# A change to a kernel

A Trainium2 kernel in Tile for eight cores. Each change is traced through the code before it is run; then its result is given, and at the end why.

## The reference

~~~python
import math
import jax, jax.numpy as jnp
from jax import lax
import numpy as np
D_MODEL = 1024
BATCH = 1
SEQ = 2048
DEPTH = 1
EXPAND = 2
D_MIX = EXPAND * D_MODEL
D_CONV = D_MIX // 2
D_LRU = D_MIX - D_CONV
N_CONV_HEADS = 8
N_LRU_HEADS = 16
LRU_HEAD_DIM = D_LRU // N_LRU_HEADS
SHORT_CONV_WIDTH = 3
LRU_CONV_WIDTH = 4
RG_LRU_C = 8.0
RMS_EPS = 1e-6
IN_COLS = 4 * D_CONV + 2 * D_LRU
kernel_name = "hymba_shortconv_rglru_hybrid"
def rms_norm(x, g):
    xf = x.astype(jnp.float32)
    xf = xf * lax.rsqrt(jnp.mean(xf * xf, axis=-1, keepdims=True) + RMS_EPS)
    return xf.astype(x.dtype) * g
def headwise_rms_norm(y, n_heads, g):
    b, s, d = y.shape
    yh = y.reshape(b, s, n_heads, d // n_heads).astype(jnp.float32)
    yh = yh * lax.rsqrt(jnp.mean(yh * yh, axis=-1, keepdims=True) + RMS_EPS)
    return yh.reshape(b, s, d).astype(y.dtype) * g
def causal_depthwise_conv(u, w):
    k_width = w.shape[0]
    s = u.shape[1]
    up = jnp.pad(u, ((0, 0), (k_width - 1, 0), (0, 0)))
    out = up[:, 0:s, :] * w[0]
    for k in range(1, k_width):
        out = out + up[:, k:k + s, :] * w[k]
    return out
def short_conv_mixer(b_gate, c_gate, x_in, conv_w):
    return b_gate * causal_depthwise_conv(c_gate * x_in, conv_w)
def _lru_combine(left, right):
    a1, b1 = left
    a2, b2 = right
    return a1 * a2, a2 * b1 + b2
def rg_lru_mixer(x_in, conv_w, conv_b, w_a, b_a, w_i, b_i, lam):
    bsz, s, d = x_in.shape
    u = causal_depthwise_conv(x_in, conv_w) + conv_b
    uh = u.reshape(bsz, s, N_LRU_HEADS, LRU_HEAD_DIM)
    r = jax.nn.sigmoid(jnp.einsum('bshd,hde->bshe', uh, w_a).reshape(bsz, s, d) + b_a)
    i = jax.nn.sigmoid(jnp.einsum('bshd,hde->bshe', uh, w_i).reshape(bsz, s, d) + b_i)
    log_a = RG_LRU_C * r.astype(jnp.float32) * jax.nn.log_sigmoid(lam.astype(jnp.float32))
    a = jnp.exp(log_a)
    mult = jnp.sqrt(-jnp.expm1(2.0 * log_a))
    drive = mult * (i * u).astype(jnp.float32)
    _, h = lax.associative_scan(_lru_combine, (a, drive), axis=1)
    return h.astype(x_in.dtype)
def setup_float32(seed: int = 0) -> dict:
    key = jax.random.key(0)
    ks = jax.random.split(key, 16)
    f32 = jnp.float32
    x = jax.random.normal(ks[0], (BATCH, SEQ, D_MODEL), f32)
    ln_g = 1.0 + 0.02 * jax.random.normal(ks[1], (D_MODEL,), f32)
    w_in = jax.random.normal(ks[2], (D_MODEL, IN_COLS), f32) * D_MODEL ** -0.5
    conv_w = jax.random.normal(ks[3], (SHORT_CONV_WIDTH, D_CONV), f32) * SHORT_CONV_WIDTH ** -0.5
    lru_conv_w = jax.random.normal(ks[4], (LRU_CONV_WIDTH, D_LRU), f32) * LRU_CONV_WIDTH ** -0.5
    lru_conv_b = 0.02 * jax.random.normal(ks[5], (D_LRU,), f32)
    w_a = jax.random.normal(ks[6], (N_LRU_HEADS, LRU_HEAD_DIM, LRU_HEAD_DIM), f32) * LRU_HEAD_DIM ** -0.5
    b_a = 0.02 * jax.random.normal(ks[7], (D_LRU,), f32)
    w_i = jax.random.normal(ks[8], (N_LRU_HEADS, LRU_HEAD_DIM, LRU_HEAD_DIM), f32) * LRU_HEAD_DIM ** -0.5
    b_i = 0.02 * jax.random.normal(ks[9], (D_LRU,), f32)
    a_init = jax.random.uniform(ks[10], (D_LRU,), f32, minval=0.9, maxval=0.999)
    lam = jnp.log(a_init) - jnp.log1p(-a_init)
    conv_out_g = 1.0 + 0.02 * jax.random.normal(ks[11], (D_CONV,), f32)
    lru_out_g = 1.0 + 0.02 * jax.random.normal(ks[12], (D_LRU,), f32)
    w_out = jax.random.normal(ks[13], (D_MIX, D_MODEL), f32) * D_MIX ** -0.5
    final_g = 1.0 + 0.02 * jax.random.normal(ks[14], (D_MODEL,), f32)
    return {"x": x, "ln_g": ln_g, "w_in": w_in, "conv_w": conv_w,
            "lru_conv_w": lru_conv_w, "lru_conv_b": lru_conv_b,
            "w_a": w_a, "b_a": b_a, "w_i": w_i, "b_i": b_i, "lam": lam,
            "conv_out_g": conv_out_g, "lru_out_g": lru_out_g,
            "w_out": w_out, "final_g": final_g}
def reference_float32(x, ln_g, w_in, conv_w, lru_conv_w, lru_conv_b, w_a, b_a, w_i, b_i,
              lam, conv_out_g, lru_out_g, w_out, final_g):
    h = x
    for _ in range(DEPTH):
        xn = rms_norm(h, ln_g)
        proj = jnp.einsum('bsd,de->bse', xn, w_in)
        splits = [D_CONV, 2 * D_CONV, 3 * D_CONV, 4 * D_CONV, 4 * D_CONV + D_LRU]
        b_gate, c_gate, x_conv, g_conv, x_lru, g_lru = jnp.split(proj, splits, axis=-1)
        y_conv = short_conv_mixer(b_gate, c_gate, x_conv, conv_w)
        y_conv = headwise_rms_norm(y_conv, N_CONV_HEADS, conv_out_g) * jax.nn.silu(g_conv)
        y_lru = rg_lru_mixer(x_lru, lru_conv_w, lru_conv_b, w_a, b_a, w_i, b_i, lam)
        y_lru = headwise_rms_norm(y_lru, N_LRU_HEADS, lru_out_g) * jax.nn.silu(g_lru)
        y = jnp.concatenate([y_conv, y_lru], axis=-1)
        h = h + jnp.einsum('bse,ed->bsd', y, w_out)
    return rms_norm(h, final_g)
_drawn_inputs = setup_float32
def setup_float32(seed=0):
    import zlib
    import numpy as np
    out = dict(_drawn_inputs(seed))
    spreads = {}
    factors = {'ln_g': 2.87,
     'b_a': 8.0,
     'b_i': 8.0,
     'conv_out_g': 32.34,
     'lru_out_g': 32.691,
     'final_g': 8.26,
     'lru_conv_b': 3.058}
    for name, (base, spread) in spreads.items():
        noise = np.random.default_rng([zlib.crc32(name.encode()), seed]).standard_normal(out[name].shape)
        drawn = base * np.exp(spread * noise) if base else spread * noise
        out[name] = __import__('jax').numpy.asarray(drawn.astype(out[name].dtype))
    for name, factor in factors.items():
        out[name] = (out[name] * factor).astype(out[name].dtype)
    return out
def setup_inputs():
    return {k: jnp.asarray(v).astype(jnp.bfloat16) for k, v in setup_float32(0).items()}
def reference(**inputs):
    out = reference_float32(**{k: v.astype(jnp.float32) for k, v in inputs.items()})
    return jax.tree.map(lambda v: v.astype(jnp.bfloat16), out)
~~~

## The kernel

This version passes the check below.

~~~python
from contextlib import ExitStack
import ml_dtypes
import numpy as np
import concourse.bass as bass
from concourse import mybir
from concourse.libnrt import PhysicalAddress, get_dma_mask_from_physical, logical_to_physical_core_id
ACT = mybir.ActivationFunctionType
ALU = mybir.AluOpType
AX = mybir.AxisListType
BF = mybir.dt.bfloat16
F32 = mybir.dt.float32
NLE = "natural_log_exp_and_others"
SILU = "silu_and_others"
ALL8 = [list(range(8))]
def input_shard_spec():
    return {"x": (None, ("core_a", "core_b", "hbm"), None)}
def constants():
    ca = np.zeros((128, 384), np.float32)
    ca[:, :128] = np.eye(128)
    ca[:, 128:256] = 1.0 / 128
    for h in range(2):
        ca[h * 64:h * 64 + 64, 256 + h * 64:320 + h * 64] = 1.0 / 64
    ct = np.zeros((8, 32), np.float32)
    for r in range(8):
        for i in range(8):
            ct[r, i] = 1.0 if (0 < i < r) else 0.0
            ct[r, 8 + i] = 0.0 if (i < r or i == 0) else 1.0
            ct[r, 16 + i] = 1.0 if i < r else 0.0
            ct[r, 24 + i] = 1.0 if i == r - 1 else 0.0
    return ca.astype(ml_dtypes.bfloat16), ct
def kernel(tc, ins, outs):
    nc = tc.nc
    pe, dve, act, pl, sp = nc.tensor, nc.vector, nc.scalar, nc.gpsimd, nc.sync
    ca, ct = constants()
    ca_d = nc.inline_tensor(ca, name="const_a")
    ct_d = nc.inline_tensor(ct, name="const_t")
    x2 = ins["x"].rearrange("b s d -> (b s) d")
    out2 = outs[0].rearrange("b s d -> (b s) d")
    w_in, w_out = ins["w_in"], ins["w_out"]
    with ExitStack() as st:
        st.enter_context(tc.manual_schedule(engines={mybir.EngineType.PE, mybir.EngineType.Activation, mybir.EngineType.Pool,
                                                    mybir.EngineType.SP}))
        P = st.enter_context(tc.sbuf_pool(name="P", bufs=1))
        R = st.enter_context(tc.sbuf_pool(name="R", bufs=2))
        PS = st.enter_context(tc.psum_pool(name="PS", bufs=6))
        PG = st.enter_context(tc.psum_pool(name="PG", bufs=2))
        def T(name, shape, dt=BF, tag=None):
            return P.tile(shape, dt, name=name, tag=tag or name)
        def psum(name, dt=F32, n=512):
            return PS.tile([128, n], dt, name=name, tag="ps")
        def psg(name):
            return PG.tile([128, 512], F32, name=name, tag="pg")
        xt = [T(f"x{i}", [128, 1024]) for i in range(2)]
        cat = T("cat", [128, 384])
        lgr = T("lgr", [8, 128])
        rows = T("rows", [104, 128])
        sp.dma_start(out=xt[0][:], in_=x2[0:128, :])
        act.dma_start(out=xt[1][:], in_=x2[128:256, :])
        sp.dma_start(out=cat[:], in_=ca_d[:, :])
        act.dma_start(out=lgr[:], in_=ins["ln_g"].rearrange("(j p) -> j p", p=128))
        off = {}
        r0 = 0
        for nm, n in (("lam", 8), ("lru_conv_w", 32), ("lru_conv_b", 8), ("b_a", 8), ("b_i", 8), ("conv_w", 24),
                      ("conv_out_g", 8), ("lru_out_g", 8)):
            src = ins[nm]
            src = src.rearrange("k (j p) -> (k j) p", p=128) if len(src.shape) == 2 else src.rearrange("(j p) -> j p", p=128)
            pl.dma_start(out=rows[r0:r0 + n, :], in_=src)
            off[nm] = r0
            r0 += n
        wgc = T("wgc", [128, 4, 8, 256], tag="big0")
        wxl = T("wxl", [128, 4, 8, 256], tag="big1")
        wgl = T("wgl", [128, 4, 8, 256])
        wc1 = T("wc1", [128, 2, 8, 512])
        wcv = [[T(f"wc{q}{i}", [128, 8, 512]) for i in range(2)] if q != 1 else [wc1[:, 0], wc1[:, 1]] for q in range(3)]
        loads = []
        def after(ins, other):
            tc.add_manual_dep(ins.ins, other.ins.name,
                              mybir.DependencyInfo(mybir.DependencyClass.Sync, mybir.DependencyReason.DATA))
        def big_load(out, in_):
            ins = sp.dma_start(out=out, in_=in_)
            if len(loads) >= 3:
                after(ins, loads[-3])
            loads.append(ins)
        def wload(t, col, n):
            big_load(t, w_in[:, col:col + n].rearrange("(k p) c -> p k c", p=128))
        for p in range(4):
            wload(wgc[:, p], 3072 + 256 * p, 256)
        pid = sp.partition_id()
        tab = T("tab", [128, 32], F32)
        wload(wxl[:, 0], 4096, 256)
        sp.dma_start(out=tab[:], in_=ct_d[bass.ds(pid, 1), :].squeeze(0).partition_broadcast(128))
        wag = T("wag", [128, 8, 128])
        wig = T("wig", [128, 8, 128])
        zz = T("zz", [128, 512], tag="m1")
        dve.memset(zz[:], 0.0)
        dve.memset(wag[:].bitcast(mybir.dt.uint32), 0)
        dve.memset(wig[:].bitcast(mybir.dt.uint32), 0)
        for s in range(2):
            for w, t in (("w_a", wag), ("w_i", wig)):
                sp.dma_start(out=t[s * 64:(s + 1) * 64, :, s * 64:(s + 1) * 64],
                             in_=ins[w].rearrange("(j s) d e -> s d j e", s=2)[s])
        for p in range(1, 4):
            wload(wxl[:, p], 4096 + 256 * p, 256)
        fg = T("fg", [128, 1024])
        for i in range(2):
            for q, col in ((1, 1024), (2, 2048), (0, 0)):
                for c in range(2):
                    wload(wcv[q][i][:, :, 256 * c:256 * c + 256], col + 512 * i + 256 * c, 256)
        for p in range(4):
            wload(wgl[:, p], 5120 + 256 * p, 256)
        woa = T("woa", [128, 2, 4, 1024], tag="big0")
        wo = [woa[:, 0], woa[:, 1]] + [T(f"wo{i}", [128, 4, 1024])[:] for i in (2, 3)]
        def wo_load(i):
            for c in range(2):
                r = i * 512 + c * 256
                big_load(wo[i][:, 2 * c:2 * c + 2, :], w_out[r:r + 256, :].rearrange("(k p) d -> p k d", p=128))
        wo_load(0)
        wo_load(1)
        ident = cat[:, 0:128]
        act.preload_act_table_set(NLE)
        epst = T("epst", [128, 2], F32)
        dve.memset(epst[:, 0:1], 1e-6)
        dve.memset(epst[:, 1:2], 1e-18)
        warm = psg("warm")
        xT = T("xT", [128, 8, 260])
        ss = T("ss", [128, 8], F32)
        scr = T("scr", [128, 1024])
        xn = [T(f"xnn{i}", [128, 1024], tag=f"xn{i}") for i in range(2)]
        lng = T("lng", [128, 8], F32)
        def ln_stats(i):
            act.activation(scr[:, 0:512], xt[i][:, 0:512], ACT.Square, scale=1.0 / 32, accum_out=ss[:, 4 * i:4 * i + 1])
            dve.scalar_tensor_tensor(scr[:, 512:1024], xt[i][:, 512:1024], 1.0 / 1024, xt[i][:, 512:1024],
                                     ALU.mult, ALU.mult, accum_out=ss[:, 4 * i + 1:4 * i + 2])
            dve.tensor_scalar(ss[:, 4 * i + 1:4 * i + 2], ss[:, 4 * i + 1:4 * i + 2], 1e-6, None, ALU.add)
            act.activation(ss[:, 4 * i + 2:4 * i + 3], ss[:, 4 * i:4 * i + 1], ACT.Ln, bias=ss[:, 4 * i + 1:4 * i + 2])
            act.activation(ss[:, 4 * i + 3:4 * i + 4], ss[:, 4 * i + 2:4 * i + 3], ACT.Exp, scale=-0.5)
        tps = {}
        def ln_transpose(i):
            dve.tensor_scalar(xn[i][:], xt[i][:], ss[:, 4 * i + 3:4 * i + 4], None, ALU.mult)
            tp = tps[i] = PS.tile([128, 8, 128], BF, name="tp", tag="ps")
            for k in range(8):
                pe.transpose(tp[:, k, :], xn[i][:, k * 128:(k + 1) * 128], ident)
        def ln_evac(i):
            lo = 4 + i * 128
            tp = tps[i]
            for k0, k1 in ((0, 3), (3, 5)):
                dve.tensor_tensor(xT[:, k0:k1, lo:lo + 128], tp[:, k0:k1],
                                  lng[:, k0:k1].unsqueeze(2).to_broadcast([128, k1 - k0, 128]), ALU.mult)
            for k in (5, 6, 7):
                act.activation(xT[:, k, lo:lo + 128], tp[:, k, :], ACT.Copy, scale=lng[:, k:k + 1])
        def warm_up(n):
            for _ in range(n):
                pe.matmul(warm[:], lhsT=zz[:, 0:128], rhs=zz[:], start=True, stop=True)
        warm_up(9)
        ln_stats(0)
        pl0 = psg("pl0")
        pl0b = pl0[:].bitcast(BF)
        pe.transpose(pl0b[:, 0:8], lgr[:], ident[0:8, 0:8])
        dve.tensor_copy(lng[:], pl0b[:, 0:8])
        ln_stats(1)
        ln_transpose(0)
        warm_up(4)
        ln_transpose(1)
        warm_up(2)
        ln_evac(0)
        ln_evac(1)
        hx = T("hx", [128, 8, 4])
        dve.tensor_copy(hx[:], xT[:, :, 256:260])
        evh = T("evh", [128, 8, 32])
        with tc.collective(replica_groups=ALL8, shared_outs=[evh[:]], sems=1) as cc:
            inc = cc.remote_dma_broadcast_einops(evh[:], hx[:].rearrange("p k f -> p (k f)"), remote_sem=cc.sems[0],
                                                 repeat="R p f -> S p R f")
            cc.wait_inc(cc.sems[0], inc, acquire=[evh[:]])
        sgc = T("sgc", [128, 8, 256])
        gps = {}
        def g_mm(w, p, lo, n):
            for t in range(2):
                for k in range(8):
                    pe.matmul(gps[p][:, t * 256 + lo:t * 256 + lo + n], lhsT=w[:, p, k, t * 128:(t + 1) * 128],
                              rhs=xT[:, k, 4 + lo:4 + lo + n], start=(k == 0), stop=(k == 7))
        def g_silu(p, sg):
            act.activation(sg[:, 2 * p:2 * p + 2, :], gps[p][:].rearrange("p (t s) -> p t s", t=2), ACT.Silu)
        for p in range(2):
            gps[p] = psum("gps")
            g_mm(wgc, p, 0, 128)
        for p in range(2):
            g_mm(wgc, p, 128, 128)
        pp = psg("pp")
        ppb = pp[:].bitcast(BF)
        pe.transpose(ppb[:, 0:104], rows[:], ident[0:104, 0:104])
        prm = T("prm", [128, 104], F32)
        dve.tensor_copy(prm[:], ppb[:, 0:104])
        def pcol(nm, idx):
            return prm[:, off[nm] + idx:off[nm] + idx + 1]
        lam = prm[:, off["lam"]:off["lam"] + 8]
        ls = T("ls", [128, 8, 8], F32)
        L = lambda i: ls[:, i, :]
        s4 = T("s4", [128, 8], F32)
        hba = T("hba", [128, 16], F32)
        dve.tensor_scalar(L(7), lam, -1.0, None, ALU.mult)
        dve.tensor_tensor(L(0), lam, L(7), ALU.max)
        act.activation(L(1), L(0), ACT.Exp, scale=-1.0)
        dve.tensor_scalar(L(2), L(1), 1.0, None, ALU.add)
        act.activation(L(3), L(2), ACT.Ln)
        act.preload_act_table_set(SILU)
        dve.tensor_scalar(L(4), L(2), -1.0, None, ALU.add)
        dve.tensor_tensor(L(4), L(1), L(4), ALU.subtract)
        dve.reciprocal(L(5), L(2))
        dve.tensor_tensor(L(4), L(4), L(5), ALU.mult)
        dve.tensor_scalar(L(7), L(7), 0.0, None, ALU.max)
        dve.tensor_tensor(L(4), L(4), L(7), ALU.add)
        dve.tensor_tensor(L(3), L(3), L(4), ALU.add)
        dve.tensor_scalar(s4[:], L(3), -4.0, None, ALU.mult)
        dve.tensor_scalar(hba[:], prm[:, off["b_a"]:off["b_a"] + 16], 0.5, None, ALU.mult)
        for p in range(2):
            g_silu(p, sgc)
        for p in range(2, 4):
            gps[p] = psum("gps")
            g_mm(wgc, p, 0, 256)
            g_silu(p, sgc)
        for j in range(8):
            pl.tensor_scalar(sgc[:, j, :], sgc[:, j, :], pcol("conv_out_g", j), 0.0, ALU.mult, ALU.add)
        htmp = T("htmp", [128, 32, 8])
        dve.tensor_tensor(htmp[:], evh[:].rearrange("p r f -> p f r"),
                          tab[:, 24:32].unsqueeze(1).to_broadcast([128, 32, 8]), ALU.mult)
        with nc.allow_low_precision("one nonzero term"):
            dve.tensor_reduce(xT[:, :, 0:4], htmp[:].rearrange("p (k f) r -> p k f r", f=4), AX.X, ALU.add)
        la = T("la", [128, 8, 256], F32)
        t2 = T("t2", [128, 8, 256], F32)
        iu = T("iu", [128, 8, 256])
        rsum = T("rsum", [128, 8], F32)
        pxs, ubs = {}, {}
        def pe_x(j):
            pxs[j] = psum("px")
            for k in range(8):
                pe.matmul(pxs[j][:, 0:260], lhsT=wxl[:, j // 2, k, (j % 2) * 128:(j % 2 + 1) * 128], rhs=xT[:, k, :],
                          start=(k == 0), stop=(k == 7))
        def u_taps(j):
            px = pxs[j]
            u32 = R.tile([128, 256], F32, name="u32", bufs=3)
            act.activation(u32[:], px[:, 1:257], ACT.Identity, scale=pcol("lru_conv_w", j), bias=pcol("lru_conv_b", j))
            for k in (1, 2):
                dve.scalar_tensor_tensor(u32[:], px[:, 1 + k:257 + k], pcol("lru_conv_w", k * 8 + j), u32[:], ALU.mult, ALU.add)
            ubs[j] = R.tile([128, 256], BF, name="ub", bufs=3)
            dve.scalar_tensor_tensor(ubs[j][:], px[:, 4:260], pcol("lru_conv_w", 24 + j), u32[:], ALU.mult, ALU.add)
        def gates(j):
            pg = psg("pg")
            pe.matmul(pg[:, 0:256], lhsT=wag[:, j, :], rhs=ubs[j][:], start=True, stop=True)
            pe.matmul(pg[:, 256:512], lhsT=wig[:, j, :], rhs=ubs[j][:], start=True, stop=True)
            rt = R.tile([128, 256], F32, name="rt")
            act.activation(rt[:], pg[:, 0:256], ACT.Tanh, scale=0.5, bias=hba[:, j:j + 1], accum_out=rsum[:, j:j + 1])
            it = R.tile([128, 256], BF, name="it")
            act.activation(it[:], pg[:, 256:512], ACT.Tanh, scale=0.5, bias=hba[:, 8 + j:9 + j])
            pl.tensor_scalar(la[:, j, :], rt[:], s4[:, j:j + 1], s4[:, j:j + 1], ALU.mult, ALU.add)
            if j % 2 == 0:
                i1 = R.tile([128, 256], F32, name="i1", bufs=1)
                pl.tensor_scalar(i1[:], it[:], 1.0, 1.0, ALU.mult, ALU.add)
                pl.tensor_tensor(iu[:, j, :], i1[:], ubs[j][:], ALU.mult)
            else:
                dve.scalar_tensor_tensor(iu[:, j, :], it[:], 1.0, ubs[j][:], ALU.add, ALU.mult)
        cs = T("cs", [128, 8, 260])
        y_t = T("y_t", [128, 8, 256])
        sqc = T("sqc", [128, 8, 256], tag="sq")
        cvs, cxs, cxp = {}, {}, {}
        def proj(q, h, out, lo, n):
            for k in range(8):
                pe.matmul(out, lhsT=wcv[q][h // 4][:, k, (h % 4) * 128:(h % 4 + 1) * 128], rhs=xT[:, k, lo:lo + n],
                          start=(k == 0), stop=(k == 7))
        def conv_c(h):
            pc = psum("pc")
            proj(1, h, pc[:, 0:260], 0, 260)
            act.copy(cs[:, h, :], pc[:, 0:260])
        def conv_x(h):
            px = psum("pxc")
            proj(2, h, px[:, 0:260], 0, 260)
            cxs[h] = R.tile([128, 260], BF, name="cx", bufs=4)
            cxp[h] = px
        def conv_cx(h):
            px = cxp[h]
            dve.tensor_tensor(cxs[h][:], cs[:, h, :], px[:, 0:260], ALU.mult)
        def taps(h, on_pool):
            if h % 2 == 0:
                cvs[h // 2] = R.tile([128, 2, 256], F32, name="cv", bufs=2)
            cv = cvs[h // 2][:, h % 2, :]
            cx = cxs[h]
            w = [pcol("conv_w", 8 * k + h) for k in range(3)]
            if on_pool:
                tmp = R.tile([128, 256], F32, name="ctmp", bufs=1)
                pl.tensor_scalar(cv, cx[:, 2:258], w[0], 0.0, ALU.mult, ALU.add)
                for k in (1, 2):
                    pl.tensor_scalar(tmp[:], cx[:, 2 + k:258 + k], w[k], 0.0, ALU.mult, ALU.add)
                    pl.tensor_tensor(cv, cv, tmp[:], ALU.add)
            else:
                dve.tensor_scalar(cv, cx[:, 2:258], w[0], None, ALU.mult)
                for k in (1, 2):
                    dve.scalar_tensor_tensor(cv, cx[:, 2 + k:258 + k], w[k], cv, ALU.mult, ALU.add)
        def conv_b(i):
            pb = psum("pb")
            for t in range(2):
                proj(0, 2 * i + t, pb[:, t * 256:(t + 1) * 256], 4, 256)
            return pb
        def conv_y(i, pb):
            s = slice(2 * i, 2 * i + 2)
            dve.tensor_tensor(y_t[:, s, :], cvs[i][:], pb[:].rearrange("p (t s) -> p t s", t=2), ALU.mult)
            act.activation(sqc[:, s, :], y_t[:, s, :], ACT.Square)
        pe_x(0)
        pe_x(1)
        u_taps(0)
        for j in range(8):
            if j < 6:
                pe_x(j + 2)
            else:
                conv_x(j - 6)
            if j < 7:
                u_taps(j + 1)
            if j % 2 == 1 and j < 7:
                conv_c(j // 2)
            if j == 7:
                conv_c(3)
                conv_x(2)
            gates(j)
            if j == 4:
                act.activation(t2[:, 0:4, :], la[:, 0:4, :], ACT.Tanh, scale=-1.0)
        act.activation(t2[:, 4:8, :], la[:, 4:8, :], ACT.Tanh, scale=-1.0)
        carry = T("carry", [128, 16], F32)
        at = T("at", [128, 8], F32)
        m1 = {}
        mu = {}
        G = [slice(0, 4), slice(4, 8)]
        act.preload_act_table_set(NLE)
        def decay_a(g):
            act.activation(la[:, G[g], :], la[:, G[g], :], ACT.Exp)
        def decay_l(g):
            m1[g] = T("m1", [128, 4, 256], F32, tag=("m1", "sq")[g])
            act.activation(m1[g][:], t2[:, G[g], :], ACT.Ln, scale=0.5, bias=epst[:, 1:2])
            act.activation(t2[:, G[g], :], t2[:, G[g], :], ACT.Ln, bias=1.0)
            dve.tensor_tensor(m1[g][:], m1[g][:], t2[:, G[g], :], ALU.subtract)
        def decay_m(g):
            mu[g] = T("mu", [128, 4, 256], tag=("scr", "mu1")[g])
            act.activation(mu[g][:], m1[g][:], ACT.Exp, scale=0.5)
            dve.tensor_tensor(iu[:, G[g], :], mu[g][:], iu[:, G[g], :], ALU.mult)
        def scan1(j):
            dve.tensor_tensor_scan(t2[:, j, :], la[:, j, :], iu[:, j, :], 0.0, ALU.mult, ALU.add)
        def X(*hs):
            for h in hs:
                conv_x(h)
        def C(*hs):
            for h in hs:
                conv_c(h)
        def norm(i, sq, mat, z):
            sl = slice(2 * i, 2 * i + 2)
            ps = psg("pn")
            pe.matmul(ps[:], lhsT=mat, rhs=sq[:, sl, :].rearrange("p t s -> p (t s)"), start=True, stop=True)
            l1 = R.tile([128, 512], F32, name="l1")
            act.activation(l1[:], ps[:], ACT.Ln, bias=epst[:, 0:1])
            r1 = R.tile([128, 512], BF, name="r1")
            act.activation(r1[:], l1[:], ACT.Exp, scale=-0.5)
            dve.tensor_tensor(z[:, sl, :], z[:, sl, :], r1[:].rearrange("p (t s) -> p t s", t=2), ALU.mult)
        def conv_norm(i):
            norm(i, sqc, cat[:, 128:256], sgc)
        def gate_y(eng, i):
            sl = slice(2 * i, 2 * i + 2)
            eng.tensor_tensor(sgc[:, sl, :], sgc[:, sl, :], y_t[:, sl, :], ALU.mult)
        decay_l(0)
        decay_a(0)
        decay_m(0)
        C(4, 5)
        decay_l(1)
        decay_a(1)
        decay_m(1)
        for j in range(4):
            scan1(j)
        dve.scalar_tensor_tensor(at[:], rsum[:], 256.0, s4[:], ALU.add, ALU.mult)
        act.activation(carry[:, 0:8], at[:], ACT.Exp)
        for j in range(4, 8):
            scan1(j)
        carry_done = dve.tensor_copy(carry[:, 8:16], t2[:, :, 255:256].rearrange("p j o -> p (j o)"))
        conv_cx(0)
        taps(0, True)
        conv_cx(1)
        taps(1, True)
        conv_cx(2)
        X(3)
        conv_cx(3)
        taps(2, True)
        taps(3, True)
        pb0 = conv_b(0)
        conv_y(0, pb0)
        gate_y(pl, 0)
        X(4, 5)
        conv_cx(4)
        conv_cx(5)
        every = T("every", [128, 8, 16], F32)
        with tc.collective(replica_groups=ALL8, shared_outs=[every[:]], sems=1) as cc:
            taps(4, True)
            inc = cc.remote_dma_broadcast_einops(every[:], carry[:], remote_sem=cc.sems[0], repeat="R p f -> S p R f")
            cc.wait_inc(cc.sems[0], inc, acquire=[every[:]])
        del loads[:]
        loads += [carry_done] * 3
        wo_load(2)
        wo_load(3)
        sp.dma_start(out=fg[:], in_=ins["final_g"][:].partition_broadcast(128))
        C(6, 7)
        taps(5, False)
        pb1 = conv_b(1)
        conv_norm(0)
        conv_y(1, pb1)
        gate_y(pl, 1)
        cA = T("cA", [128, 8, 8], F32)
        cH = T("cH", [128, 8, 8], F32)
        cS = T("cS", [128, 8, 8], F32)
        ev = every[:].rearrange("p r (w j) -> p w j r", w=2)
        def tb(c):
            return tab[:, c:c + 8].unsqueeze(1).to_broadcast([128, 8, 8])
        def fl(t):
            return t[:].rearrange("p j r -> p (j r)")
        dve.tensor_tensor(cA[:], ev[:, 0], tb(0), ALU.mult)
        dve.tensor_tensor(cA[:], cA[:], tb(8), ALU.add)
        dve.tensor_tensor(cH[:], ev[:, 1], tb(16), ALU.mult)
        dve.tensor_tensor_scan(fl(cS), fl(cA), fl(cH), 0.0, ALU.mult, ALU.add)
        hb = T("hb", [128, 8, 256], tag="cs")
        def scan2(j):
            dve.tensor_tensor_scan(hb[:, j, :], la[:, j, :], iu[:, j, :], cS[:, j, 7:8], ALU.mult, ALU.add)
        X(6, 7)
        conv_cx(6)
        conv_cx(7)
        pb2 = conv_b(2)
        conv_norm(1)
        conv_y(2, pb2)
        gate_y(pl, 2)
        taps(6, False)
        taps(7, False)
        pb3 = conv_b(3)
        conv_y(3, pb3)
        gate_y(dve, 3)
        for k in range(8):
            w = wo[2 + k // 4][:, k % 4, :]
            pl.tensor_scalar(w, w, pcol("lru_out_g", k), 0.0, ALU.mult, ALU.add)
        conv_norm(2)
        for j in range(8):
            scan2(j)
        sgl = T("sgl", [128, 8, 256])
        zc, zl = sgc, sgl
        sql = T("sql", [128, 8, 256], tag="m1")
        for p in range(2):
            gps[p] = psum("gps")
            g_mm(wgl, p, 0, 256)
        conv_norm(3)
        act.preload_act_table_set(SILU)
        for p in range(2, 4):
            gps[p] = psum("gps")
            g_mm(wgl, p, 0, 256)
        def gate_h(i):
            sl = slice(2 * i, 2 * i + 2)
            act.activation(sql[:, sl, :], hb[:, sl, :], ACT.Square)
            dve.tensor_tensor(sgl[:, sl, :], sgl[:, sl, :], hb[:, sl, :], ALU.mult)
        g_silu(0, sgl)
        g_silu(1, sgl)
        gate_h(0)
        g_silu(2, sgl)
        gate_h(1)
        g_silu(3, sgl)
        gate_h(2)
        gate_h(3)
        act.preload_act_table_set(NLE)
        scr = T("scr2", [128, 1024], tag="scr")
        ot = [T(f"ot{i}", [128, 1024], tag=f"xn{i}") for i in range(2)]
        fs = T("fs", [128, 8], F32)
        po = {}
        def po_first(i, d):
            po[i, d] = psum("po")
            if i == 1:
                pe.matmul(po[i, d][:], lhsT=ident, rhs=xt[i][:, d * 512:(d + 1) * 512], start=True, stop=False)
        def po_mm(i, d, z, half, ks):
            for k in ks:
                pe.matmul(po[i, d][:], lhsT=z[:, k, i * 128:(i + 1) * 128],
                          rhs=wo[half * 2 + k // 4][:, k % 4, d * 512:(d + 1) * 512],
                          start=(i == 0 and half == 0 and k == 0), stop=(half == 1 and k == 7))
        hres = T("hres", [128, 2, 512], F32, tag="sq")
        def fin_sq(i, d):
            sl = slice(d * 512, (d + 1) * 512)
            h = po[i, d][:]
            if i == 0:
                dve.tensor_tensor(hres[:, d, :], po[i, d][:], xt[i][:, sl], ALU.add)
                h = hres[:, d, :]
            act.activation(scr[:, sl], h, ACT.Square, scale=1.0 / 32, accum_out=fs[:, 4 * i + d:4 * i + d + 1])
            return h
        def fin_out(i, hs):
            b = 4 * i
            act.activation(fs[:, b + 2:b + 3], fs[:, b + 1:b + 2], ACT.Ln, bias=fs[:, b:b + 1])
            act.activation(fs[:, b + 3:b + 4], fs[:, b + 2:b + 3], ACT.Exp, scale=-0.5)
            act.activation(scr[:, 0:512], hs[0], ACT.Copy, scale=fs[:, b + 3:b + 4])
            dve.scalar_tensor_tensor(ot[i][:, 512:1024], hs[1], fs[:, b + 3:b + 4], fg[:, 512:1024], ALU.mult, ALU.mult)
            dve.tensor_tensor(ot[i][:, 0:512], scr[:, 0:512], fg[:, 0:512], ALU.mult)
        def half0(i, d):
            po_first(i, d)
            po_mm(i, d, zc, 0, range(8))
        def last(i):
            hs = []
            for d in range(2):
                po_mm(i, d, zl, 1, range(8))
                hs.append(fin_sq(i, d))
                if d == 0:
                    dve.tensor_scalar(fs[:, 4 * i:4 * i + 1], fs[:, 4 * i:4 * i + 1], 1e-6, None, ALU.add)
            fin_out(i, hs)
        def lru_norm(i):
            norm(i, sql, cat[:, 256:384], sgl)
        half0(0, 0)
        lru_norm(0)
        lru_norm(1)
        half0(0, 1)
        lru_norm(2)
        lru_norm(3)
        half0(1, 0)
        last(0)
        half0(1, 1)
        last(1)
        fin = [T(f"fin{i}", [128, 8, 1024], tag=("big1", "wc1")[i]) for i in range(2)]
        groups = [(0, (1, 4)), (0, (2, 5)), (0, (6, 3, 7))] + [(1, (r,)) for r in (1, 4, 2, 5, 6, 3, 7)]
        def sem_of(i, r):
            return [n for n, (gi, rs) in enumerate(groups) if gi == i and r in rs][0]
        with tc.collective(replica_groups=ALL8, shared_outs=[fin[0][:], fin[1][:]], sems=len(groups)) as cc:
            for arm in tc.SwitchCoreId([mybir.EngineType.Pool], n=128):
                rank = arm.logical % 8
                root = logical_to_physical_core_id(arm.logical - rank, arm.node_id_4, trn_type="TRN2")
                mask = get_dma_mask_from_physical(arm.pa.phys, root)
                dst = PhysicalAddress.from_phys(root, node_id=arm.node_id_4)
                for i in range(2):
                    if rank != 0:
                        cc.remote_dma(fin[i][:, rank, :], ot[i][:], remote_sem=cc.sems[sem_of(i, rank)], pid=dst.pnc,
                                      routing_id=dst.rid, dma_engine_mask=mask)
                if rank == 0:
                    cc.wait_entry_barrier(synchronizes=[fin[0][:], fin[1][:]])
                    for i, rs in groups:
                        cc.wait_inc(cc.sems[sem_of(i, rs[0])], sum(16 if r < 4 else 8 for r in rs),
                                    acquire=[fin[i][:, r, :] for r in rs])
        o4 = out2.rearrange("(r i p) d -> i p r d", r=8, i=2)
        with tc.If(pid == 0):
            for n, (i, rs) in enumerate(groups):
                if n in (0, 3):
                    sp.dma_start(out=o4[i][:, 0], in_=ot[i][:])
                for r in rs:
                    sp.dma_start(out=o4[i][:, r], in_=fin[i][:, r, :])
~~~

## The check

Each version is built for the chip and then run in the instruction-level simulator with its race detector on. The run must end, and the outputs must be finite and agree with the reference within bounds. A version can fail by a data race, a semaphore race, a deadlock, NaN or inf, wrong values, a read of memory that it has not written, or a refusal by the build. The simulator fills memory that was never written with NaN and refuses most reads of bytes that still belong to an earlier tile. Tile gives a tile its slot at its first write; tiles of one tag take their slots in the order in which the code first writes them, while other ready work may be reordered; a deadlock over slots is found when the kernel is built.

## Change 1, to the kernel above

~~~diff
--- before.py
+++ after.py
@@ -38,8 +38,9 @@
     out2 = outs[0].rearrange("b s d -> (b s) d")
     w_in, w_out = ins["w_in"], ins["w_out"]
     with ExitStack() as st:
-        st.enter_context(tc.manual_schedule(engines={mybir.EngineType.PE, mybir.EngineType.Activation, mybir.EngineType.Pool,
-                                                    mybir.EngineType.SP}))
+        E = mybir.EngineType
+        region = ExitStack()
+        region.enter_context(tc.manual_schedule(engines={E.PE, E.Activation, E.Pool, E.SP}))
         P = st.enter_context(tc.sbuf_pool(name="P", bufs=1))
         R = st.enter_context(tc.sbuf_pool(name="R", bufs=2))
         PS = st.enter_context(tc.psum_pool(name="PS", bufs=6))
@@ -266,10 +267,13 @@
             for k in range(8):
                 pe.matmul(out, lhsT=wcv[q][h // 4][:, k, (h % 4) * 128:(h % 4 + 1) * 128], rhs=xT[:, k, lo:lo + n],
                           start=(k == 0), stop=(k == 7))
+        pcs = {}
+        def pe_c(h):
+            pcs[h] = psum("pc")
+            proj(1, h, pcs[h][:, 0:260], 0, 260)
         def conv_c(h):
-            pc = psum("pc")
-            proj(1, h, pc[:, 0:260], 0, 260)
-            act.copy(cs[:, h, :], pc[:, 0:260])
+            pe_c(h)
+            act.copy(cs[:, h, :], pcs[h][:, 0:260])
         def conv_x(h):
             px = psum("pxc")
             proj(2, h, px[:, 0:260], 0, 260)
@@ -302,6 +306,8 @@
         def conv_y(i, pb):
             s = slice(2 * i, 2 * i + 2)
             dve.tensor_tensor(y_t[:, s, :], cvs[i][:], pb[:].rearrange("p (t s) -> p t s", t=2), ALU.mult)
+        def conv_sq(i):
+            s = slice(2 * i, 2 * i + 2)
             act.activation(sqc[:, s, :], y_t[:, s, :], ACT.Square)
         pe_x(0)
         pe_x(1)
@@ -309,18 +315,21 @@
         for j in range(8):
             if j < 6:
                 pe_x(j + 2)
-            else:
-                conv_x(j - 6)
             if j < 7:
                 u_taps(j + 1)
             if j % 2 == 1 and j < 7:
                 conv_c(j // 2)
+            if j == 6:
+                conv_x(0)
+                conv_c(3)
             if j == 7:
-                conv_c(3)
+                conv_x(1)
                 conv_x(2)
             gates(j)
             if j == 4:
                 act.activation(t2[:, 0:4, :], la[:, 0:4, :], ACT.Tanh, scale=-1.0)
+        region.close()
+        st.enter_context(tc.manual_schedule())
         act.activation(t2[:, 4:8, :], la[:, 4:8, :], ACT.Tanh, scale=-1.0)
         carry = T("carry", [128, 16], F32)
         at = T("at", [128, 8], F32)
@@ -334,10 +343,12 @@
             m1[g] = T("m1", [128, 4, 256], F32, tag=("m1", "sq")[g])
             act.activation(m1[g][:], t2[:, G[g], :], ACT.Ln, scale=0.5, bias=epst[:, 1:2])
             act.activation(t2[:, G[g], :], t2[:, G[g], :], ACT.Ln, bias=1.0)
+        def decay_s(g):
             dve.tensor_tensor(m1[g][:], m1[g][:], t2[:, G[g], :], ALU.subtract)
         def decay_m(g):
             mu[g] = T("mu", [128, 4, 256], tag=("scr", "mu1")[g])
             act.activation(mu[g][:], m1[g][:], ACT.Exp, scale=0.5)
+        def drive(g):
             dve.tensor_tensor(iu[:, G[g], :], mu[g][:], iu[:, G[g], :], ALU.mult)
         def scan1(j):
             dve.tensor_tensor_scan(t2[:, j, :], la[:, j, :], iu[:, j, :], 0.0, ALU.mult, ALU.add)
@@ -351,61 +362,90 @@
             sl = slice(2 * i, 2 * i + 2)
             ps = psg("pn")
             pe.matmul(ps[:], lhsT=mat, rhs=sq[:, sl, :].rearrange("p t s -> p (t s)"), start=True, stop=True)
-            l1 = R.tile([128, 512], F32, name="l1")
+            l1 = R.tile([128, 512], F32, name="l1", bufs=1)
             act.activation(l1[:], ps[:], ACT.Ln, bias=epst[:, 0:1])
-            r1 = R.tile([128, 512], BF, name="r1")
+            r1 = R.tile([128, 512], BF, name="r1", bufs=4)
             act.activation(r1[:], l1[:], ACT.Exp, scale=-0.5)
-            dve.tensor_tensor(z[:, sl, :], z[:, sl, :], r1[:].rearrange("p (t s) -> p t s", t=2), ALU.mult)
+            return lambda: dve.tensor_tensor(z[:, sl, :], z[:, sl, :], r1[:].rearrange("p (t s) -> p t s", t=2), ALU.mult)
         def conv_norm(i):
-            norm(i, sqc, cat[:, 128:256], sgc)
+            return norm(i, sqc, cat[:, 128:256], sgc)
         def gate_y(eng, i):
             sl = slice(2 * i, 2 * i + 2)
             eng.tensor_tensor(sgc[:, sl, :], sgc[:, sl, :], y_t[:, sl, :], ALU.mult)
         decay_l(0)
         decay_a(0)
         decay_m(0)
-        C(4, 5)
         decay_l(1)
         decay_a(1)
-        decay_m(1)
-        for j in range(4):
-            scan1(j)
-        dve.scalar_tensor_tensor(at[:], rsum[:], 256.0, s4[:], ALU.add, ALU.mult)
-        act.activation(carry[:, 0:8], at[:], ACT.Exp)
-        for j in range(4, 8):
-            scan1(j)
-        carry_done = dve.tensor_copy(carry[:, 8:16], t2[:, :, 255:256].rearrange("p j o -> p (j o)"))
         conv_cx(0)
         taps(0, True)
         conv_cx(1)
         taps(1, True)
+        dve.scalar_tensor_tensor(at[:], rsum[:], 256.0, s4[:], ALU.add, ALU.mult)
         conv_cx(2)
+        taps(2, True)
+        for h in (4, 5):
+            pe_c(h)
+            dve.tensor_copy(cs[:, h, :], pcs[h][:, 0:260])
         X(3)
         conv_cx(3)
-        taps(2, True)
         taps(3, True)
+        decay_s(0)
         pb0 = conv_b(0)
-        conv_y(0, pb0)
-        gate_y(pl, 0)
         X(4, 5)
         conv_cx(4)
+        taps(4, True)
         conv_cx(5)
+        conv_y(0, pb0)
+        drive(0)
+        gate_y(dve, 0)
+        C(6, 7)
+        decay_m(1)
+        act.activation(carry[:, 0:8], at[:], ACT.Exp)
+        scan1(0)
+        scan1(1)
+        scan1(2)
+        decay_s(1)
+        scan1(3)
+        drive(1)
+        for j in range(4, 8):
+            scan1(j)
+        carry_done = dve.tensor_copy(carry[:, 8:16], t2[:, :, 255:256].rearrange("p j o -> p (j o)"))
         every = T("every", [128, 8, 16], F32)
         with tc.collective(replica_groups=ALL8, shared_outs=[every[:]], sems=1) as cc:
-            taps(4, True)
             inc = cc.remote_dma_broadcast_einops(every[:], carry[:], remote_sem=cc.sems[0], repeat="R p f -> S p R f")
             cc.wait_inc(cc.sems[0], inc, acquire=[every[:]])
+        taps(5, True)
         del loads[:]
         loads += [carry_done] * 3
         wo_load(2)
         wo_load(3)
         sp.dma_start(out=fg[:], in_=ins["final_g"][:].partition_broadcast(128))
-        C(6, 7)
-        taps(5, False)
+        conv_sq(0)
         pb1 = conv_b(1)
-        conv_norm(0)
+        X(6, 7)
+        z0 = conv_norm(0)
         conv_y(1, pb1)
-        gate_y(pl, 1)
+        conv_sq(1)
+        conv_cx(6)
+        conv_cx(7)
+        gate_y(dve, 1)
+        taps(6, False)
+        taps(7, False)
+        pb2 = conv_b(2)
+        pb3 = conv_b(3)
+        z1 = conv_norm(1)
+        conv_y(3, pb3)
+        conv_sq(3)
+        gate_y(dve, 3)
+        conv_y(2, pb2)
+        conv_sq(2)
+        gate_y(dve, 2)
+        for k in range(8):
+            w = wo[2 + k // 4][:, k % 4, :]
+            pl.tensor_scalar(w, w, pcol("lru_out_g", k), 0.0, ALU.mult, ALU.add)
+        z0()
+        z1()
         cA = T("cA", [128, 8, 8], F32)
         cH = T("cH", [128, 8, 8], F32)
         cS = T("cS", [128, 8, 8], F32)
@@ -414,55 +454,49 @@
             return tab[:, c:c + 8].unsqueeze(1).to_broadcast([128, 8, 8])
         def fl(t):
             return t[:].rearrange("p j r -> p (j r)")
-        dve.tensor_tensor(cA[:], ev[:, 0], tb(0), ALU.mult)
-        dve.tensor_tensor(cA[:], cA[:], tb(8), ALU.add)
-        dve.tensor_tensor(cH[:], ev[:, 1], tb(16), ALU.mult)
-        dve.tensor_tensor_scan(fl(cS), fl(cA), fl(cH), 0.0, ALU.mult, ALU.add)
+        def combine():
+            dve.tensor_tensor(cA[:], ev[:, 0], tb(0), ALU.mult)
+            dve.tensor_tensor(cA[:], cA[:], tb(8), ALU.add)
+            dve.tensor_tensor(cH[:], ev[:, 1], tb(16), ALU.mult)
+            dve.tensor_tensor_scan(fl(cS), fl(cA), fl(cH), 0.0, ALU.mult, ALU.add)
         hb = T("hb", [128, 8, 256], tag="cs")
         def scan2(j):
             dve.tensor_tensor_scan(hb[:, j, :], la[:, j, :], iu[:, j, :], cS[:, j, 7:8], ALU.mult, ALU.add)
-        X(6, 7)
-        conv_cx(6)
-        conv_cx(7)
-        pb2 = conv_b(2)
-        conv_norm(1)
-        conv_y(2, pb2)
-        gate_y(pl, 2)
-        taps(6, False)
-        taps(7, False)
-        pb3 = conv_b(3)
-        conv_y(3, pb3)
-        gate_y(dve, 3)
-        for k in range(8):
-            w = wo[2 + k // 4][:, k % 4, :]
-            pl.tensor_scalar(w, w, pcol("lru_out_g", k), 0.0, ALU.mult, ALU.add)
-        conv_norm(2)
-        for j in range(8):
-            scan2(j)
+        combine()
         sgl = T("sgl", [128, 8, 256])
         zc, zl = sgc, sgl
         sql = T("sql", [128, 8, 256], tag="m1")
-        for p in range(2):
+        gps[0] = psum("gps")
+        g_mm(wgl, 0, 0, 256)
+        z3 = conv_norm(3)
+        z2 = conv_norm(2)
+        act.preload_act_table_set(SILU)
+        for p in range(1, 4):
             gps[p] = psum("gps")
             g_mm(wgl, p, 0, 256)
-        conv_norm(3)
-        act.preload_act_table_set(SILU)
-        for p in range(2, 4):
-            gps[p] = psum("gps")
-            g_mm(wgl, p, 0, 256)
+        def sq_h(i):
+            sl = slice(2 * i, 2 * i + 2)
+            act.activation(sql[:, sl, :], hb[:, sl, :], ACT.Square)
         def gate_h(i):
             sl = slice(2 * i, 2 * i + 2)
-            act.activation(sql[:, sl, :], hb[:, sl, :], ACT.Square)
             dve.tensor_tensor(sgl[:, sl, :], sgl[:, sl, :], hb[:, sl, :], ALU.mult)
+        scan2(0)
+        scan2(1)
+        z3()
+        z2()
+        for j in range(2, 8):
+            scan2(j)
         g_silu(0, sgl)
         g_silu(1, sgl)
-        gate_h(0)
+        sq_h(0)
         g_silu(2, sgl)
-        gate_h(1)
+        sq_h(1)
         g_silu(3, sgl)
-        gate_h(2)
-        gate_h(3)
         act.preload_act_table_set(NLE)
+        sq_h(2)
+        sq_h(3)
+        for i in range(4):
+            gate_h(i)
         scr = T("scr2", [128, 1024], tag="scr")
         ot = [T(f"ot{i}", [128, 1024], tag=f"xn{i}") for i in range(2)]
         fs = T("fs", [128, 8], F32)
@@ -504,13 +538,15 @@
                     dve.tensor_scalar(fs[:, 4 * i:4 * i + 1], fs[:, 4 * i:4 * i + 1], 1e-6, None, ALU.add)
             fin_out(i, hs)
         def lru_norm(i):
-            norm(i, sql, cat[:, 256:384], sgl)
+            return norm(i, sql, cat[:, 256:384], sgl)
+        def lru_norm(i):
+            return norm(i, sql, cat[:, 256:384], sgl)
         half0(0, 0)
-        lru_norm(0)
-        lru_norm(1)
+        lru_norm(0)()
+        lru_norm(1)()
         half0(0, 1)
-        lru_norm(2)
-        lru_norm(3)
+        lru_norm(2)()
+        lru_norm(3)()
         half0(1, 0)
         last(0)
         half0(1, 1)
~~~

### Trace

1. The hunks, in order.
- Schedule: the first `manual_schedule` (PE, Activation, Pool, SP) moves to its own `region` stack.
- `conv_c` splits into `pe_c` plus a copy; `pcs` holds the PSUM tile (tag "ps", 6 slots).
- `conv_y` loses its Square, which becomes `conv_sq` (`sqc`, tag "sq").
- The j loop: `conv_x(0)` and `conv_c(3)` at j=6, `conv_x(1)` and `conv_x(2)` at j=7. Then `region.close()` and `manual_schedule()` with no engine list.
- `decay_l` loses its subtract (now `decay_s`), and `decay_m` loses its product (now `drive`). Tiles: `m1`, `t2`, `mu`, `iu`.
- `norm` returns a lambda for its last product; `l1` gets bufs=1, `r1` bufs=4.
- The middle section is reordered: taps, PSUM projections, scans, the carry collective, gates.
- `combine`, `scan2`, the `gps` order, `sq_h` and `gate_h` are reordered.
- `lru_norm` returns the lambda, is defined twice, and its calls gain `()`.

2. Region change. The pools are entered on `st`, and `region.close()` comes while they are open. No tile is freed by it. The second context now lists every engine, so DVE also follows code order. Whether closing out of nesting order is allowed is not printed; nothing shown forbids it.

3. PSUM tag "ps". First writes at the end of the loop: c2, x0 (j=6), c3, x1, x2 (j=7). Then c4, c5, x3, pb0, x4, x5, c6, c7, pb1, x6, x7, pb2, pb3, gps0. At loop end x0, x1, x2 are held until `conv_cx`, and c3 is freed by `act.copy`, so three slots serve c4, c5, x3. DVE order is cx0, cx1, `at`, cx2, copy c4, copy c5, cx3; each waits only on earlier PE and Activation work. Later x6, x7, pb1, pb2, pb3 are five live tiles, freed by `conv_y(1)`, cx6, cx7, `conv_y(3)`, `conv_y(2)`. No PE write waits on a reader that needs a later PE write. Closed.

4. Tag "cx", 4 slots. `conv_cx(4)` needs `taps(0)` finished, `conv_cx(5)` needs `taps(1)`, cx6 needs `taps(2)`, cx7 needs `taps(3)`; all four taps stand earlier on Pool.

5. Tag "cv", 2 slots. `taps(4, True)` first writes `cvs[2]`, which needs `cvs[0]` freed by `conv_y(0, pb0)`, now later in the code. Is this a cycle? Pool stops in `taps(4)`; DVE goes on with `conv_cx(5)` (needs `taps(1)`, done) and then `conv_y(0)` (needs taps 0 and 1, and pb0). None needs `taps(4)`. With per-engine order Pool merely waits. `cvs[3]` at `taps(6, False)` follows `conv_y(1)`. No cycle in the printed dependencies.

6. Who writes `m1` before `decay_m` reads it? Old code in `decay_l`: Ln into `m1`, Ln into `t2`, then `dve.tensor_tensor(m1[g][:], m1[g][:], t2[:, G[g], :], ALU.subtract)`. New calls for g=0: `decay_l(0)`, `decay_a(0)`, `decay_m(0)`, and much later `decay_s(0)`, after `taps(3, True)`.
`decay_m(0)` is `act.activation(mu[g][:], m1[g][:], ACT.Exp, scale=0.5)`. Tile takes dependencies from the order in which accesses are written, so this Exp depends on the first Ln only, and `decay_s(0)` becomes a write that follows the read. Nothing rereads `m1[0]`.

7. For g=1: `decay_l(1)`, `decay_a(1)`, ..., `C(6, 7)`, `decay_m(1)`, carry Exp, scan1 0 to 2, `decay_s(1)`, `scan1(3)`, `drive(1)`. The Exp again precedes the subtract. Both halves are affected.

8. What value results? Write t = tanh(|log a|), held in `t2`. Intended: `m1` = ln(t/2) - ln(1+t), so mu = sqrt(t/(2(1+t))). Since 1 - exp(-2|log a|) = 2t/(1+t), that is half of `mult`, and `iu` holds twice i*u, so the product is right. Now mu = sqrt(t/2), too large by sqrt(1+t). It is finite, and no access is unordered: read then write is a tracked dependency.

9. Does headwise normalisation hide the factor? `lam` comes from `a_init` uniform in 0.9 to 0.999, so |log_sigmoid(lam)| runs from 0.001 to 0.105. Times 8 and r near 0.5, |log a| runs from about 0.004 to 0.42, and t to about 0.4. The factor spans 1.00 to 1.18 between channels of one head of 64, and it varies with r over tokens. A common scale divides out; a spread of about 5 percent stays. `lru_out_g` is scaled by 32.691, so the mixers dominate the residual x. Since the LRU is one of two branches of similar size, a few percent of the output's size is wrong. The bound itself is not printed.

10. Scans and drive. `scan1(0)` overwrites `t2` row 0 after `decay_s(0)` read it, and rows 4 to 7 are written after `decay_s(1)`. `drive(0)` and `drive(1)` precede their scans. `carry[:, 0:8]` depends on `at`, written earlier. These close.

11. Slots of shared tags. "sq": `m1[1]` is last read by `decay_s(1)`, and `conv_sq(0)` comes later on ACT; DVE reaches `decay_s(1)` without needing `sqc`. "m1": `sql` is first written by `sq_h(0)`, long after `decay_s(0)`. "scr": `mu[0]` ends at `drive(0)`, before `scr2`. "cs": `hb` at `scan2(0)` follows `conv_cx(7)`.

12. Norm lambdas. `r1` has 4 slots for norms 0, 1, 3, 2; z0 and z1 run before z3 and z2, and `lru_norm(0)` takes the slot freed by z0. `conv_sq(i)` is written before each `conv_norm(i)`. Each z follows its `gate_y` on `sgc`, and the products commute. Space: `r1` grows by 2 KiB and `l1` shrinks by 2 KiB, so the sum is unchanged. The duplicate `lru_norm` is harmless.

13. Carry collective. `carry_done` precedes the send, and no DVE work before it needs `taps(5, True)`, now after the wait on Pool. `conv_y(2)` needs `taps(5)` but stands later. `combine()` reads `every` after the acquire. No hang.

14. Tables and operands. The Tanh of rows 4 to 7 precedes the NLE load; Ln and Exp of norms 3 and 2 precede the SILU load. `dve.tensor_copy(cs[:, h, :], pcs[h][:, 0:260])` reads PSUM and writes SBUF, which the Trainium skill's PSUM page allows for VectorE.

15. Weighing. The certain fault is steps 6 to 8: on every schedule, `mu` is computed before the subtract, in both groups. It is finite and properly ordered, so wrong values are forecast. The remaining doubt is whether the bounds would admit a few percent, and how the builder treats the inversion in step 5.

Verdict before the run: it gives wrong values (chance of passing: 7 in 100).

### Result

The version gave wrong values.

~~~text
AssertionError: relative error 5.092342e-02 > 2e-2
assert 0.0509234173163631 < 0.02
~~~

## Trying a fix

Steps 6 to 8 found it: `decay_m` reads `m1` before `decay_s` subtracts, for both groups. Step 9's spread fits the relative error 5.092342e-02 against the bound 2e-2. Each `decay_s(g)` must precede `decay_m(g)`; moving the subtract keeps the Scalar order and the split helpers.

~~~diff
--- before.py
+++ after.py
@@ -375,4 +375,5 @@
         decay_l(0)
         decay_a(0)
+        decay_s(0)
         decay_m(0)
         decay_l(1)
@@ -391,5 +392,4 @@
         conv_cx(3)
         taps(3, True)
-        decay_s(0)
         pb0 = conv_b(0)
         X(4, 5)
@@ -401,4 +401,5 @@
         gate_y(dve, 0)
         C(6, 7)
+        decay_s(1)
         decay_m(1)
         act.activation(carry[:, 0:8], at[:], ACT.Exp)
@@ -406,5 +407,4 @@
         scan1(1)
         scan1(2)
-        decay_s(1)
         scan1(3)
         drive(1)
~~~

Each Exp now depends on the subtract, so `mu` regains the division by 1+t. The new wait is of Scalar on Vector: `decay_s(g)` needs only logarithms written earlier on Scalar, and the Vector work before it needs nothing from `decay_m(g)`, so no cycle arises. No tile or slot changes. The scans still write `t2` after its readers. A smaller numeric fault hidden under the 5 percent is the remaining risk, and nothing in the reordered norms or gates shows one. Chance of passing: 93 in 100.

The patched version passed the check.

The pass confirms that subtracting before each Exp restores the values, and that the new waits close no cycle; the patched version was not run on a chip. It gives up part of change 1's order: the convolution work that change 1 placed on Vector ahead of `decay_s(0)` now follows it, and `scan1(0)` to `scan1(2)` now follow `decay_s(1)`. Moving `decay_m(0)` and `decay_m(1)` below their subtracts, and still above `drive(0)` and `drive(1)`, should also restore the values. No run tested the move of one group's subtract alone.

## Why change 1 failed

The deciding rule is the code's order: Tile tracks dependencies from the accesses as they are written, so a read placed before an in-place update properly receives the old value, and no race is reported. Before the change the subtract was the last line of `decay_l`, and each `decay_l(g)` was called before `decay_m(g)`, which protected every call. A chip would compute the same wrong formula, since the error lies in the program's arithmetic (not run).

The trace in hindsight. The trace's forecast was right and by the right cause. Steps 6 to 8 decided it, and step 9 carried it past the normalisation. Recounted: 8 × 0.5 × 0.105 = 0.42, tanh 0.42 ≈ 0.40, sqrt(1.40) ≈ 1.18; all agree. Step 12's space count also holds: `r1` goes from two to four slots of 1 KiB, `l1` from two to one of 2 KiB.

One remark in step 13 is false: it places `taps(5, True)` "after the wait on Pool", but `cc.wait_inc` by default executes nothing and holds no engine. Later reads and writes of `every` wait for the count, and `taps(5, True)` is not one of them, so the step's conclusion of no hang is unaffected.

The result settles step 15's doubt about the bound, printed as 2e-2. Step 5's inversion of `taps(4, True)` before `conv_y(0, pb0)` stands in the patched version too, so it does not block the build; neither does step 2's closing of `region`. Steps 2 and 5 had rested on unseen builder behaviour.

To carry over. When a helper that updates a tile in place is split so its parts can be scheduled apart, check at each call site that the in-place write still precedes every read that needs the updated value: dependency tracking keeps the written order, including a wrong one.
